# Feed-forward in four parts of 3, 3, 3 and 2 column blocks, with the hidden-activation buffer moved to phase-scoped pools and deeper weight staging

A Trainium2 kernel in Tile, reviewed for correctness before it was run.

## The reference

~~~python
import jax, jax.numpy as jnp
from jax import lax
import numpy as np
D_MODEL = 2048
BATCH = 1
SEQ = 256
DEPTH = 2
CHUNK = 64
EPS = 1e-6
N_EVEN = (DEPTH + 1) // 2
N_ODD = DEPTH // 2
GMLP_BLOCK = 128
A_HEADS = 8
A_HEAD_DIM = D_MODEL // 2 // A_HEADS
D_A = A_HEADS * A_HEAD_DIM
POOL_WINDOWS = (2, 4, 8, 16)
B_GROUPS = len(POOL_WINDOWS)
B_GROUP_DIM = D_MODEL // 2 // B_GROUPS
D_B = B_GROUPS * B_GROUP_DIM
C_HEADS = 16
Q_LORA = 512
KV_LORA = 512
NOPE_DIM = 128
ROPE_DIM = 64
V_DIM = 128
ROPE_THETA = 10000.0
Q_BLOCK = 128
D_FF = -(-8 * D_MODEL // (3 * 256)) * 256
kernel_name = "hybrid_gmlp_pool_mla_stream_trunk"
def rmsnorm(x, g):
    xf = x.astype(jnp.float32)
    y = xf * lax.rsqrt(jnp.mean(xf * xf, axis=-1, keepdims=True) + EPS)
    return (y * g.astype(jnp.float32)).astype(x.dtype)
def apply_rope(x, cos, sin):
    xf = x.astype(jnp.float32)
    half = x.shape[-1] // 2
    x1, x2 = xf[..., :half], xf[..., half:]
    return jnp.concatenate([x1 * cos - x2 * sin, x2 * cos + x1 * sin], axis=-1).astype(x.dtype)
def gmlp_mixer(uv, g_v, w_s, b_s):
    B_, S_, _ = uv.shape
    uv = jax.nn.gelu(uv)
    u, v = uv[..., :D_A], uv[..., D_A:]
    v = rmsnorm(v, g_v)
    nb = S_ // GMLP_BLOCK
    v = v.reshape(B_, nb, GMLP_BLOCK, A_HEADS, A_HEAD_DIM)
    pos_chunk = jnp.arange(GMLP_BLOCK) // CHUNK
    mask = (pos_chunk[None, :] <= pos_chunk[:, None]).astype(w_s.dtype)
    w = w_s * mask[None]
    mix = jnp.einsum('hts,bnshd->bnthd', w, v) + jnp.swapaxes(b_s, 0, 1)[None, None, :, :, None]
    return u * mix.reshape(B_, S_, D_A)
def multi_scale_pool(z, w_pool, scale):
    B_, S_, _ = z.shape
    zg = z.reshape(B_, S_, B_GROUPS, B_GROUP_DIM)
    cs = jnp.cumsum(zg.astype(jnp.float32), axis=1)
    cs = jnp.pad(cs, ((0, 0), (1, 0), (0, 0), (0, 0)))
    t1 = jnp.arange(1, S_ + 1)
    outs = []
    for g, win in enumerate(POOL_WINDOWS):
        c = cs[:, :, g]
        lo = jnp.pad(c, ((0, 0), (win - 1, 0), (0, 0)))[:, :S_]
        cnt = jnp.minimum(t1, win).astype(jnp.float32)[None, :, None]
        outs.append((c[:, 1:] - lo) / cnt)
    pooled = jnp.stack(outs, axis=2)
    d = (pooled - zg.astype(jnp.float32)).astype(z.dtype)
    y = jnp.einsum('bsgc,gcd->bsgd', d, w_pool).reshape(B_, S_, D_B)
    return y * scale
def mla(h, w_in_c, g_cq, g_ckv, w_uq, w_ukv, w_out_c, cos, sin):
    B_, S_, _ = h.shape
    p = h @ w_in_c
    c_q = p[..., :Q_LORA]
    c_kv = p[..., Q_LORA:Q_LORA + KV_LORA]
    k_rope = apply_rope(p[..., Q_LORA + KV_LORA:], cos, sin)
    q = (rmsnorm(c_q, g_cq) @ w_uq).reshape(B_, S_, C_HEADS, NOPE_DIM + ROPE_DIM)
    q_nope = q[..., :NOPE_DIM]
    q_rope = apply_rope(q[..., NOPE_DIM:], cos[:, None, :], sin[:, None, :])
    kv = (rmsnorm(c_kv, g_ckv) @ w_ukv).reshape(B_, S_, C_HEADS, NOPE_DIM + V_DIM)
    k_nope, v = kv[..., :NOPE_DIM], kv[..., NOPE_DIM:]
    nq = S_ // Q_BLOCK
    key_chunk = jnp.arange(S_) // CHUNK
    sm_scale = (NOPE_DIM + ROPE_DIM) ** -0.5
    def to_blocks(t):
        return jnp.moveaxis(t.reshape(B_, nq, Q_BLOCK, *t.shape[2:]), 1, 0)
    def attend(args):
        qn, qr, blk = args
        s = (jnp.einsum('bqhd,bkhd->bhqk', qn, k_nope)
             + jnp.einsum('bqhr,bkr->bhqk', qr, k_rope)).astype(jnp.float32) * sm_scale
        q_chunk = (blk * Q_BLOCK + jnp.arange(Q_BLOCK)) // CHUNK
        mask = key_chunk[None, :] <= q_chunk[:, None]
        s = jnp.where(mask[None, None], s, -jnp.inf)
        pr = jax.nn.softmax(s, axis=-1).astype(v.dtype)
        return jnp.einsum('bhqk,bkhd->bqhd', pr, v)
    o = lax.map(attend, (to_blocks(q_nope), to_blocks(q_rope), jnp.arange(nq)))
    o = jnp.moveaxis(o, 0, 1).reshape(B_, S_, C_HEADS * V_DIM)
    return o @ w_out_c
def swiglu(h, w_gate, w_up, w_down):
    return (jax.nn.silu(h @ w_gate) * (h @ w_up)) @ w_down
def setup_inputs(seed: int = 0) -> dict:
    key = jax.random.key(seed)
    ks = jax.random.split(key, 24)
    f32 = jnp.float32
    def w(k, shape, fan_in):
        return jax.random.normal(k, shape, f32) * (fan_in ** -0.5)
    def gain(k, shape):
        return 1.0 + 0.05 * jax.random.normal(k, shape, f32)
    return {
        'x': jax.random.normal(ks[0], (BATCH, SEQ, D_MODEL), f32),
        'g_mix': gain(ks[1], (DEPTH, D_MODEL)),
        'g_ffn': gain(ks[2], (DEPTH, D_MODEL)),
        'g_final': gain(ks[3], (D_MODEL,)),
        'w_in_ab': w(ks[4], (N_EVEN, D_MODEL, 2 * D_A + D_B), D_MODEL),
        'g_v': gain(ks[5], (N_EVEN, D_A)),
        'w_s': w(ks[6], (N_EVEN, A_HEADS, GMLP_BLOCK, GMLP_BLOCK), GMLP_BLOCK),
        'b_s': 1.0 + 0.1 * jax.random.normal(ks[7], (N_EVEN, A_HEADS, GMLP_BLOCK), f32),
        'w_pool': w(ks[8], (N_EVEN, B_GROUPS, B_GROUP_DIM, B_GROUP_DIM), B_GROUP_DIM),
        'pool_scale': 1.0 + 0.1 * jax.random.normal(ks[9], (N_EVEN, D_B), f32),
        'w_out_ab': w(ks[10], (N_EVEN, D_A + D_B, D_MODEL), D_A + D_B),
        'w_in_c': w(ks[11], (N_ODD, D_MODEL, Q_LORA + KV_LORA + ROPE_DIM), D_MODEL),
        'g_cq': gain(ks[12], (N_ODD, Q_LORA)),
        'g_ckv': gain(ks[13], (N_ODD, KV_LORA)),
        'w_uq': w(ks[14], (N_ODD, Q_LORA, C_HEADS * (NOPE_DIM + ROPE_DIM)), Q_LORA),
        'w_ukv': w(ks[15], (N_ODD, KV_LORA, C_HEADS * (NOPE_DIM + V_DIM)), KV_LORA),
        'w_out_c': w(ks[16], (N_ODD, C_HEADS * V_DIM, D_MODEL), C_HEADS * V_DIM),
        'w_gate': w(ks[17], (DEPTH, D_MODEL, D_FF), D_MODEL),
        'w_up': w(ks[18], (DEPTH, D_MODEL, D_FF), D_MODEL),
        'w_down': w(ks[19], (DEPTH, D_FF, D_MODEL), D_FF),
    }
def reference(x, g_mix, g_ffn, g_final, w_in_ab, g_v, w_s, b_s, w_pool, pool_scale, w_out_ab,
              w_in_c, g_cq, g_ckv, w_uq, w_ukv, w_out_c, w_gate, w_up, w_down):
    S_ = x.shape[1]
    pos = jnp.arange(S_, dtype=jnp.float32)
    inv_freq = ROPE_THETA ** (-jnp.arange(0, ROPE_DIM, 2, dtype=jnp.float32) / ROPE_DIM)
    ang = pos[:, None] * inv_freq[None, :]
    cos, sin = jnp.cos(ang), jnp.sin(ang)
    for layer in range(DEPTH):
        i = layer // 2
        h = rmsnorm(x, g_mix[layer])
        if layer % 2 == 0:
            p = h @ w_in_ab[i]
            a = gmlp_mixer(p[..., :2 * D_A], g_v[i], w_s[i], b_s[i])
            b = multi_scale_pool(p[..., 2 * D_A:], w_pool[i], pool_scale[i])
            mix = jnp.concatenate([a, b], axis=-1) @ w_out_ab[i]
        else:
            mix = mla(h, w_in_c[i], g_cq[i], g_ckv[i], w_uq[i], w_ukv[i], w_out_c[i], cos, sin)
        x = x + mix
        x = x + swiglu(rmsnorm(x, g_ffn[layer]), w_gate[layer], w_up[layer], w_down[layer])
    return rmsnorm(x, g_final)
_drawn_inputs = setup_inputs
def setup_inputs(seed=0):
    import zlib
    import numpy as np
    out = dict(_drawn_inputs(seed))
    spreads = {}
    factors = {'g_v': 3.106, 'g_cq': 8.0, 'g_ckv': 6.845}
    for name, (base, spread) in spreads.items():
        noise = np.random.default_rng([zlib.crc32(name.encode()), seed]).standard_normal(out[name].shape)
        drawn = base * np.exp(spread * noise) if base else spread * noise
        out[name] = __import__('jax').numpy.asarray(drawn.astype(out[name].dtype))
    for name, factor in factors.items():
        out[name] = (out[name] * factor).astype(out[name].dtype)
    return out
~~~

## The kernel before

This version passed the check below.

~~~python
from contextlib import ExitStack
import concourse.bass as bass
import concourse.tile as tile
from concourse import mybir
from concourse._compat import with_exitstack
from concourse.masks import make_identity
F32 = mybir.dt.float32
F32R = mybir.dt.float32r
AF = mybir.ActivationFunctionType
ALU = mybir.AluOpType
AX = mybir.AxisListType
P = 128
D = 2048
T = 256
KD = D // P
DFF = 5632
NF = DFF // P
PARTS = (4, 4, 3)
SEVEN = (2, 4, 6, 7)
EIGHT = tuple(j for j in range(KD // 2) if j not in SEVEN)
AHEAD = 2
EPS = 1e-6
NH = 16
SM = (128 + 64) ** -0.5
WIN = (2, 4, 8, 16)
SPLIT = 1024
@with_exitstack
def trunk(ctx: ExitStack, tc: tile.TileContext, a: dict, out: bass.AP):
    nc = tc.nc
    pool = lambda name, bufs, **kw: ctx.enter_context(tc.tile_pool(name=name, bufs=bufs, **kw))
    const = pool("const", 1)
    big = pool("big", 1)
    raws = pool("raws", 3)
    whs = pool("whs", 6)
    wls = pool("wls", 6)
    evs = pool("evs", 7)
    stat = pool("stat", 2)
    ps_mm = pool("ps_mm", 4, space=bass.MemoryType.PSUM)
    ps_sm = pool("ps_sm", 4, space=bass.MemoryType.PSUM)
    def stage(**bufs):
        st = ExitStack()
        return st, *(st.enter_context(tc.tile_pool(name=n, bufs=b)) for n, b in bufs.items())
    def ev(shape, dtype=F32):
        return evs.tile([P, *shape], dtype, name="ev")
    x = big.tile([P, 2, D], F32, name="x")
    xs = big.tile([P, KD, 2 * T], F32R, name="xs")
    pending = []
    gains = const.tile([P, a["gains"].shape[1]], F32, name="gains")
    nc.scalar.dma_start(out=gains, in_=a["gains"])
    cnt = const.tile([P, 16], F32, name="cnt")
    g_at = {}
    at = 0
    for name, n in GAINS:
        g_at[name] = at
        at += n
    def gain(name, i):
        return gains[:, g_at[name] + i:g_at[name] + i + 1]
    ones = const.tile([P, P], F32, name="ones")
    nc.vector.memset(ones, 1.0)
    ident = const.tile([P, P], F32, name="ident")
    make_identity(nc, ident)
    mhalf = const.tile([P, 2], F32, name="mhalf")
    nc.vector.memset(mhalf, -0.5)
    half = const.tile([P, 2], F32, name="half")
    nc.vector.memset(half, 0.5)
    warm = const.tile([P, 1], F32, name="warm")
    nc.scalar.activation(out=warm, in_=ones[:, 0:1], func=AF.Gelu_apprx_tanh)
    ps = ps_sm.tile([P, 512], F32, name="sm")
    for _ in range(10):
        nc.tensor.matmul(ps[:, :P], lhsT=ones, rhs=ones, start=True, stop=True)
    def split_weights(src, n):
        raw = raws.tile([P, 2 * SPLIT], F32, name="raw")
        nc.sync.dma_start(out=raw[:, :n], in_=src)
        return split_raw(raw, n)
    def split_raw(raw, n, step=SPLIT):
        parts = []
        for o in range(0, n, step):
            m = min(step, n - o)
            wh = whs.tile([P, SPLIT], F32R, name="wh")
            wl = wls.tile([P, SPLIT], F32R, name="wl")
            nc.scalar.activation(out=wh[:, :m], in_=raw[:, o:o + m], func=AF.Copy)
            nc.vector.tensor_tensor(out=wl[:, :m], in0=raw[:, o:o + m], in1=wh[:, :m].bitcast(F32), op=ALU.subtract)
            parts.append((wh, wl, m))
        return parts
    def column(w, nk, moving):
        ps = ps_mm.tile([P, 2 * T], F32, name="mm")
        k = 0
        for o in range(0, nk * P, 2 * SPLIT):
            n = min(2 * SPLIT, nk * P - o)
            for wh, wl, m in split_weights(w[:, o:o + n], n):
                for j in range(m // P):
                    product(ps, wh[:, j * P:(j + 1) * P], wl[:, j * P:(j + 1) * P], moving[:, k, :], k == 0, k == nk - 1)
                    k += 1
                    if k % 4 == 0:
                        next_pending()
        return ps
    def next_pending(n=1):
        for _ in range(min(n, len(pending))):
            pending.pop(0)()
    def product(ps, wh, wl, mv, first, last):
        if last and not first:
            nc.tensor.matmul(ps[:, :T], lhsT=wl, rhs=mv[:, :T], start=False, stop=False)
            nc.tensor.matmul(ps, lhsT=wh, rhs=mv, start=False, stop=True)
        else:
            nc.tensor.matmul(ps, lhsT=wh, rhs=mv, start=first, stop=False)
            nc.tensor.matmul(ps[:, :T], lhsT=wl, rhs=mv[:, :T], start=False, stop=last)
    def short_product(ps, wh, wl, mv, first, last):
        nc.tensor.matmul(ps[:, :T], lhsT=wh, rhs=mv[:, :T], start=first, stop=False)
        nc.tensor.matmul(ps[:, :T], lhsT=wh, rhs=mv[:, T:], start=False, stop=False)
        nc.tensor.matmul(ps[:, :T], lhsT=wl, rhs=mv[:, :T], start=False, stop=last)
    def columns(w, nk, nm, moving):
        per = (2 * SPLIT) // (nk * P)
        for m0 in range(0, nm, per):
            n = min(per, nm - m0)
            parts = split_weights(w[:, m0 * nk * P:(m0 + n) * nk * P], n * nk * P)
            for i in range(n):
                ps = ps_mm.tile([P, 2 * T], F32, name="mm")
                for k in range(nk):
                    o = (i * nk + k) * P
                    wh, wl, _ = parts[o // SPLIT]
                    s = slice(o % SPLIT, o % SPLIT + P)
                    short_product(ps, wh[:, s], wl[:, s], moving[:, k, :], k == 0, k == nk - 1)
                yield m0 + i, ps[:, :T]
    def gather_halves(ps):
        c = ev([T])
        nc.scalar.activation(out=c, in_=ps[:, T:], func=AF.Copy)
        s = ev([T])
        nc.vector.tensor_tensor(out=s, in0=ps[:, :T], in1=c, op=ALU.add)
        return s
    def split_into(dst, src, scale=None):
        if scale is None:
            nc.scalar.activation(out=dst[:, :T], in_=src, func=AF.Copy)
            nc.vector.tensor_tensor(out=dst[:, T:], in0=src, in1=dst[:, :T].bitcast(F32), op=ALU.subtract)
        else:
            nc.scalar.activation(out=dst[:, :T], in_=src, func=AF.Copy, scale=scale)
            nc.vector.scalar_tensor_tensor(out=dst[:, T:], in0=src, scalar=scale, in1=dst[:, :T].bitcast(F32),
                                           op0=ALU.mult, op1=ALU.subtract)
    def add_square(acc, src, first):
        if first:
            nc.scalar.activation(out=acc, in_=src, func=AF.Square)
        else:
            sq = ev([T])
            nc.scalar.activation(out=sq, in_=src, func=AF.Square)
            nc.vector.tensor_tensor(out=acc, in0=acc, in1=sq, op=ALU.add)
    def rstd_of(accs, n):
        ps = ps_sm.tile([P, 512], F32, name="sm")
        for t in range(2):
            for i, acc in enumerate(accs):
                nc.tensor.matmul(ps[:, t:t + 1], lhsT=acc[:, t * P:(t + 1) * P], rhs=ones[:, 0:1], start=i == 0, stop=i == len(accs) - 1)
        v = stat.tile([P, 2], F32, name="rstd_v")
        nc.vector.tensor_scalar(out=v, in0=ps[:, :2], scalar1=1.0 / n, scalar2=EPS, op0=ALU.mult, op1=ALU.add)
        tok = stat.tile([P, 2], F32, name="rtok")
        nc.gpsimd.tensor_tensor(out=tok, in0=v, in1=mhalf, op=ALU.pow)
        return tok
    def spread(tok):
        ps = ps_sm.tile([P, 512], F32, name="sm")
        for t in range(2):
            nc.tensor.matmul(ps[:, t * P:(t + 1) * P], lhsT=tok[:, t:t + 1].broadcast_to([P, P]), rhs=ident, start=True, stop=True)
        return ps[:, :T]
    def kept(ps, scale=1.0):
        r = qpool.tile([P, T], F32, name="rstd")
        nc.scalar.activation(out=r, in_=ps, func=AF.Copy, scale=scale)
        return r
    def token_product(ps, hi, lo, wh, wl, first, last):
        nc.tensor.matmul(ps, lhsT=hi, rhs=wh, start=first, stop=False)
        nc.tensor.matmul(ps, lhsT=hi, rhs=wl, start=False, stop=False)
        nc.tensor.matmul(ps, lhsT=lo, rhs=wh, start=False, stop=last)
    def block(parts, i):
        wh, wl, _ = parts[i // 2]
        s = slice(i % 2 * 512, i % 2 * 512 + 512)
        return wh[:, s], wl[:, s]
    def token_halves(nk, moving, evict, chunks):
        held = []
        for t in range(2):
            ps = ps_mm.tile([P, 512], F32, name="mm")
            for k in range(nk):
                if t == 0 and k % 4 == 0:
                    held.append(next(chunks))
                hi = moving[:, k, t * P:(t + 1) * P]
                lo = moving[:, k, T + t * P:T + (t + 1) * P]
                token_product(ps, hi, lo, *block(held[k // 4], k % 4), k == 0, k == nk - 1)
            evict(t, ps)
    def token_major(w, k0, nk, blocks, moving, evict, chunks=None):
        for c in blocks:
            pss = [ps_mm.tile([P, 512], F32, name="mm") for _ in range(2)]
            for i in range(0, nk, 4):
                if chunks is None:
                    parts = split_weights(w[c, :, (k0 + i) * 512:(k0 + i + 4) * 512], 2048)
                else:
                    parts = next(chunks)
                for k in range(i, i + 4):
                    wh, wl = block(parts, k - i)
                    for t in range(2):
                        hi = moving[:, k, t * P:(t + 1) * P]
                        lo = moving[:, k, T + t * P:T + (t + 1) * P]
                        token_product(pss[t], hi, lo, wh, wl, k == 0, k == nk - 1)
                next_pending(2)
            evict(c, pss)
    def turned(src, put):
        pt = ps_sm.tile([P, 512], F32, name="sm")
        for j in range(2):
            for t in range(2):
                o = j * T + t * P
                nc.tensor.transpose(pt[:, o:o + P], src(t, j), ident)
        put(pt)
    def into_trunk(w, k0, nk, moving, g, sums, chunks=None, scaled=None):
        def turn(m, src):
            def put(pt):
                for j in range(2):
                    split_into(xs[:, m + j, :], pt[:, j * T:(j + 1) * T], gain(g, m + j))
            def put_pair(pt):
                xg = ev([2, T])
                for j in range(2):
                    nc.scalar.activation(out=xg[:, j, :], in_=pt[:, j * T:(j + 1) * T], func=AF.Copy, scale=gain(g, m + j))
                seven = m // 2 in SEVEN
                if seven:
                    a11, a21, a12, a22 = xg[:, 0, :P], xg[:, 0, P:], xg[:, 1, :P], xg[:, 1, P:]
                    f = ev([3, P])
                    s1, s2, s4 = (f[:, i, :] for i in range(3))
                    nc.vector.tensor_tensor(out=s1, in0=a21, in1=a22, op=ALU.add)
                    nc.vector.tensor_tensor(out=s2, in0=s1, in1=a11, op=ALU.subtract)
                    nc.vector.tensor_tensor(out=a21, in0=a11, in1=a21, op=ALU.subtract)
                    nc.vector.tensor_tensor(out=s4, in0=a12, in1=s2, op=ALU.subtract)
                nc.scalar.activation(out=xs[:, m:m + 2, :T], in_=xg, func=AF.Copy)
                nc.vector.tensor_tensor(out=xs[:, m:m + 2, T:], in0=xg, in1=xs[:, m:m + 2, :T].bitcast(F32), op=ALU.subtract)
                if not seven:
                    return
                q = scaled["forms"][:, SEVEN.index(m // 2), :, :, :]
                nc.scalar.activation(out=q[:, 0, :, :], in_=f, func=AF.Copy)
                nc.vector.tensor_tensor(out=q[:, 1, :, :], in0=f, in1=q[:, 0, :, :].bitcast(F32), op=ALU.subtract)
            turned(src, put_pair if scaled else put)
        def turn_scaled(c):
            xn = []
            def two(m):
                for t in range(2 if m == 0 else 0):
                    e = ev([512])
                    nc.scalar.activation(out=e, in_=x[:, t, c * 512:(c + 1) * 512], func=AF.Copy, scale=scaled["by"][:, t:t + 1])
                    xn.append(e)
                turn(4 * c + m, lambda t, j: xn[t][:, (m + j) * P:(m + j + 1) * P])
            pending.extend([lambda: two(0), lambda: two(2)])
        def evict(c, pss):
            s = slice(c * 512, (c + 1) * 512)
            for t in range(2):
                nc.vector.tensor_tensor(out=x[:, t, s], in0=pss[t], in1=x[:, t, s], op=ALU.add)
            if g is None:
                return
            for t in range(2):
                sq = ev([512])
                nc.scalar.activation(out=sq, in_=x[:, t, s], func=AF.Square, accum_out=sums[:, t, c:c + 1])
            if g == "final":
                for t in range(2):
                    nc.vector.tensor_tensor(out=x[:, t, s], in0=x[:, t, s], in1=gfin[:, s], op=ALU.mult)
            elif scaled is None:
                for m in (4 * c, 4 * c + 2):
                    pending.append(lambda m=m: turn(m, lambda t, j: x[:, t, (m + j) * P:(m + j + 1) * P]))
            elif c == 2:
                scaled["by"], scaled["back"] = trunk_rstd(sums[:, :, :3], 1536, back=True)
                for b in range(3):
                    turn_scaled(b)
            elif c == 3:
                turn_scaled(3)
        if g != "final":
            token_major(w, k0, nk, range(4), moving, evict, chunks)
            return
        def finish(t, ps):
            s = slice(1536, 2048)
            y = x[:, t, s]
            nc.vector.tensor_tensor(out=y, in0=ps, in1=y, op=ALU.add)
            sq = ev([512])
            nc.scalar.activation(out=sq, in_=y, func=AF.Square, accum_out=sums[:, t, 3:4])
            v = stat.tile([P, 1], F32, name="rstd_s")
            nc.vector.tensor_reduce(out=v, in_=sums[:, t, :], axis=AX.X, op=ALU.add)
            nc.vector.tensor_scalar(out=v, in0=v, scalar1=1.0 / D, scalar2=EPS, op0=ALU.mult, op1=ALU.add)
            r = stat.tile([P, 1], F32, name="rtok")
            nc.gpsimd.tensor_tensor(out=r, in0=v, in1=mhalf[:, 0:1], op=ALU.pow)
            for c in (0, 2, 1, 3):
                z = x[:, t, c * 512:(c + 1) * 512]
                if c < 2:
                    nc.scalar.activation(out=z, in_=z, func=AF.Copy, scale=r)
                elif c == 2:
                    nc.vector.tensor_scalar(out=z, in0=z, scalar1=r, scalar2=None, op0=ALU.mult)
                else:
                    nc.vector.scalar_tensor_tensor(out=z, in0=z, scalar=r, in1=gfin[:, s], op0=ALU.mult, op1=ALU.mult)
                nc.sync.dma_start(out=out[:, t, c * 512:(c + 1) * 512], in_=z)
        token_major(w, k0, nk, range(3), moving, evict, chunks)
        token_halves(nk, moving, finish, chunks)
    def trunk_rstd(sums, n=D, back=False):
        v = stat.tile([P, 2], F32, name="rstd_s")
        nc.vector.tensor_reduce(out=v, in_=sums, axis=AX.X, op=ALU.add)
        nc.vector.tensor_scalar(out=v, in0=v, scalar1=1.0 / n, scalar2=EPS, op0=ALU.mult, op1=ALU.add)
        tok = stat.tile([P, 2], F32, name="rtok")
        nc.gpsimd.tensor_tensor(out=tok, in0=v, in1=mhalf, op=ALU.pow)
        if not back:
            return tok
        inv = stat.tile([P, 2], F32, name="rback")
        nc.gpsimd.tensor_tensor(out=inv, in0=v, in1=half, op=ALU.pow)
        return tok, inv
    def hidden():
        return big.tile([P, KD, 2 * T], F32R, name="hid")
    def forms():
        return big.tile([P, len(SEVEN), 2, 3, P], F32R, name="ckv")
    gfin = None
    def token_sums():
        return stat.tile([P, 2, 4], F32, name="tsum")
    vg = big.tile([P, 2, 1024], F32, name="ckv")
    vss = stat.tile([P, 2, 2], F32, name="vss")
    sums = big.tile([P, 8 + KD, T], F32, name="hid")
    acc, sq, xin = sums[:, :4, :], sums[:, 4:8, :], sums[:, 8:, :]
    pss = [[ps_mm.tile([P, 512], F32, name="mm") for t in range(2)] for c in range(2)]
    for k0 in range(0, KD, 2):
        raw = raws.tile([P, 2 * SPLIT], F32, name="raw")
        if k0 == 0:
            for k in range(2):
                nc.sync.dma_start(out=xin[:, k, :], in_=a["x"][:, k, :])
                for c in range(2 * k, 2 * k + 2):
                    nc.sync.dma_start(out=raw[:, c * 512:(c + 1) * 512], in_=a["w_v0"][0][:, c * 512:(c + 1) * 512])
        else:
            nc.sync.dma_start(out=xin[:, k0:k0 + 2, :], in_=a["x"][:, k0:k0 + 2, :])
            nc.sync.dma_start(out=raw, in_=a["w_v0"][k0 // 2])
        step = SPLIT if k0 else 512
        for k in (k0, k0 + 1):
            split_into(xs[:, k, :], xin[:, k, :], gain("mix0", k))
            parts = split_raw(raw[:, (k - k0) * 1024:(k - k0 + 1) * 1024], 1024, step)
            for c in range(2):
                wh, wl, _ = parts[c * 512 // step]
                s = slice(c * 512 % step, c * 512 % step + 512)
                for t in range(2):
                    hi = xs[:, k, t * P:(t + 1) * P]
                    lo = xs[:, k, T + t * P:T + (t + 1) * P]
                    nc.tensor.matmul(pss[c][t], lhsT=hi, rhs=wh[:, s], start=k == 0, stop=False)
                    nc.tensor.matmul(pss[c][t], lhsT=hi, rhs=wl[:, s], start=False, stop=False)
                    nc.tensor.matmul(pss[c][t], lhsT=lo, rhs=wh[:, s], start=False, stop=k == KD - 1)
        if k0 % 4 == 2:
            xk = xin[:, k0 - 2:k0 + 2, :]
            if k0 == 2:
                nc.scalar.activation(out=acc, in_=xk, func=AF.Square)
            else:
                nc.scalar.activation(out=sq, in_=xk, func=AF.Square)
                nc.vector.tensor_tensor(out=acc, in0=acc, in1=sq, op=ALU.add)
    nc.vector.tensor_tensor(out=acc[:, :2, :], in0=acc[:, :2, :], in1=acc[:, 2:, :], op=ALU.add)
    nc.vector.tensor_tensor(out=acc[:, 0, :], in0=acc[:, 0, :], in1=acc[:, 1, :], op=ALU.add)
    rtok = rstd_of([acc[:, 0, :]], D)
    rx = None
    for c in range(2):
        for t in range(2):
            s = slice(c * 512, (c + 1) * 512)
            nc.scalar.activation(out=vg[:, t, s], in_=pss[c][t], func=AF.Gelu_apprx_tanh, scale=rtok[:, t:t + 1])
            sq = ev([512])
            gone = nc.scalar.activation(out=sq, in_=vg[:, t, s], func=AF.Square, accum_out=vss[:, t, c:c + 1])
    with tc.issue_after(gone.ins):
        nc.scalar.dma_start(out=cnt, in_=a["cnt"])
        nc.scalar.dma_start(out=x, in_=a["xt"])
    vv = stat.tile([P, 2], F32, name="vv")
    nc.vector.tensor_tensor(out=vv, in0=vss[:, :, 0], in1=vss[:, :, 1], op=ALU.add)
    nc.vector.tensor_scalar(out=vv, in0=vv, scalar1=1.0 / 1024, scalar2=EPS, op0=ALU.mult, op1=ALU.add)
    vr = stat.tile([P, 2], F32, name="vr")
    nc.gpsimd.tensor_tensor(out=vr, in0=vv, in1=mhalf, op=ALU.pow)
    for t in range(2):
        nc.vector.tensor_scalar(out=vg[:, t, :], in0=vg[:, t, :], scalar1=vr[:, t:t + 1], scalar2=None, op0=ALU.mult)
    PAD = 16
    st, att, qpool = stage(att=1, qpool=2)
    pa = att.tile([P, 2, PAD + T], F32, name="pa")
    pb = att.tile([P, 2, PAD + T], F32, name="pb")
    nc.vector.memset(pa[:, :, :PAD], 0.0)
    nc.vector.memset(pb[:, :, :PAD], 0.0)
    ab = hidden()
    diff = big.tile([P, 4, 2 * T], F32R, name="sums")
    def pool_group(g, z):
        cur, step = z, 1
        for nxt in (pa, pb, pa, pb)[:g + 1]:
            nc.vector.tensor_tensor(out=nxt[:, :, PAD:], in0=cur[:, :, PAD:], in1=cur[:, :, PAD - step:PAD + T - step], op=ALU.add)
            cur, step = nxt, 2 * step
        win = WIN[g]
        d = att.tile([P, 2, T], F32, name="dd")
        nc.vector.scalar_tensor_tensor(out=d, in0=cur[:, :, PAD:], scalar=1.0 / win, in1=z[:, :, PAD:], op0=ALU.mult, op1=ALU.subtract)
        h = stat.tile([P, 2, 16], F32, name="head")
        for i in range(2):
            nc.vector.tensor_tensor(out=h[:, i, :win], in0=cur[:, i, PAD:PAD + win], in1=cnt[:, :win], op=ALU.mult)
            nc.vector.tensor_tensor(out=d[:, i, :win], in0=h[:, i, :win], in1=z[:, i, PAD:PAD + win], op=ALU.subtract)
            split_into(diff[:, 2 * (g % 2) + i, :], d[:, i, :])
    def pool_product(g):
        parts = split_weights(a["w_pool"][:, g * 512:(g + 1) * 512], 512)
        wh, wl, _ = parts[0]
        for i in range(2):
            ps = ps_mm.tile([P, 2 * T], F32, name="mm")
            for k in range(2):
                s = slice((i * 2 + k) * P, (i * 2 + k + 1) * P)
                short_product(ps, wh[:, s], wl[:, s], diff[:, 2 * (g % 2) + k, :], k == 0, k == 1)
            m = 2 * g + i
            split_into(ab[:, 8 + m, :], ps[:, :T], gain("pool", m))
    for g in range(4):
        z = qpool.tile([P, 2, PAD + T], F32, name="qn")
        nc.vector.memset(z[:, :, :PAD], 0.0)
        for i in range(2):
            ps = column(a["w_z0"][2 * g + i], KD, xs)
            if rx is None:
                rx = kept(spread(rtok))
            s = gather_halves(ps)
            nc.vector.tensor_tensor(out=z[:, i, PAD:], in0=s, in1=rx, op=ALU.mult)
        pool_group(g, z)
        if g:
            pool_product(g - 1)
    for m in range(8):
        wb = ev([2, P])
        nc.scalar.dma_start(out=wb, in_=a["w_s"][m])
        nc.gpsimd.memset(wb[64:128, 0, 0:64], 0.0)
        ps = column(a["w_u0"][m], KD, xs)
        if m == 1:
            pool_product(3)
        s = gather_halves(ps)
        nc.vector.tensor_tensor(out=s, in0=s, in1=rx, op=ALU.mult)
        u = ev([T])
        nc.scalar.activation(out=u, in_=s, func=AF.Gelu_apprx_tanh)
        mix = ps_sm.tile([P, 512], F32, name="sm")
        for t in range(2):
            nc.tensor.matmul(mix[:, t * P:(t + 1) * P], lhsT=vg[:, t, m * P:(m + 1) * P], rhs=wb[:, 0, :], start=True, stop=True)
        y = ev([T])
        for t in range(2):
            nc.vector.scalar_tensor_tensor(out=y[:, t * P:(t + 1) * P], in0=mix[:, t * P:(t + 1) * P], scalar=gain("v", m),
                                           in1=wb[:, 1, :], op0=ALU.mult, op1=ALU.add)
        nc.vector.tensor_tensor(out=y, in0=y, in1=u, op=ALU.mult)
        split_into(ab[:, m, :], y)
    st.close()
    sums, scaled = token_sums(), {"forms": forms()}
    into_trunk(a["w_o0"], 0, KD, ab, "ffn0", sums, scaled=scaled)
    def quad_seven(raw):
        sums = big.tile([P, 2048], F32, name="sums")
        sub = lambda out, p, q: nc.vector.tensor_tensor(out=out, in0=p, in1=q, op=ALU.subtract)
        b = [raw[:, i * 512:(i + 1) * 512] for i in range(4)]
        t1, t3, t2, t4 = (sums[:, i * 512:(i + 1) * 512] for i in range(4))
        sub(sums[:, :1024], raw[:, 512:1536], raw[:, :1024])
        parts = split_raw(raw[:, 1024:], 1024)
        nc.vector.tensor_tensor(out=t2, in0=t3, in1=b[0], op=ALU.add)
        sub(t4, b[3], t2)
        parts += split_raw(raw[:, :512], 512)
        parts += split_raw(sums[:, :1024], 1024)
        parts += split_raw(sums[:, 1024:], 1024)
        return dict(zip(("b22", "b21", "b11", "", "t1", "t3", "t2", "t4"), (block(parts, i) for i in range(8))))
    def quad_eight(raw, wl, high):
        parts = split_raw(raw, SPLIT)
        wh = high.tile([P, SPLIT], F32R, name="whx")
        nc.scalar.activation(out=wh, in_=raw[:, SPLIT:], func=AF.Copy)
        parts.append((wh, wl, SPLIT))
        return dict(zip(("b11", "b12", "b22", "b21"), (block(parts, i) for i in range(4))))
    def chunks_of(layer, low, high):
        wgu, wd = a[f"w_gu{layer}"], a[f"w_d{layer}"]
        todo = []
        at = 0
        for n in PARTS:
            for c in range(at, at + n):
                for j in range(KD // 2):
                    todo.append((wgu[c, j], "seven" if j in SEVEN else "eight"))
            for c in range(4):
                for i in range(0, 4 * n, 4):
                    todo.append((wd[c, :, (4 * at + i) * 512:(4 * at + i + 4) * 512], "plain"))
            at += n
        def load(src, kind):
            raw = raws.tile([P, 2 * SPLIT], F32, name="raw")
            nc.sync.dma_start(out=raw, in_=src)
            if kind != "eight":
                return raw, kind, None
            wl = low.tile([P, SPLIT], F32R, name="wlx")
            nc.scalar.activation(out=wl, in_=raw[:, SPLIT:], func=AF.Copy, scale=-1.0)
            nc.gpsimd.dma_start(out=wl, in_=src[:, SPLIT:], accum_op=ALU.add)
            return raw, kind, wl
        def split(raw, kind, wl):
            if kind == "plain":
                return split_raw(raw, 2 * SPLIT)
            return quad_seven(raw) if kind == "seven" else quad_eight(raw, wl, high)
        loaded, ready = [], []
        for n in range(len(todo)):
            while len(ready) <= AHEAD and (todo or loaded):
                while todo and len(loaded) < 2:
                    loaded.append(load(*todo.pop(0)))
                ready.append(split(*loaded.pop(0)))
            yield ready.pop(0)
    def feed_forward(layer, sums, scaled, g_next):
        forms = scaled["forms"]
        f = None
        after = token_sums()
        at = 0
        st, hds, low, high = stage(hds=2, low=2, high=1)
        chunks = chunks_of(layer, low, high)
        copy = lambda ps: (e := ev([512]), nc.scalar.activation(out=e, in_=ps, func=AF.Copy))[0]
        add = lambda out, p, q: nc.vector.tensor_tensor(out=out, in0=p, in1=q, op=ALU.add)
        for part, n in enumerate(PARTS):
            hid = hidden()
            for c in range(n):
                c11, c12, c21, c22 = (ps_mm.tile([P, 512], F32, name="mm") for _ in range(4))
                open_ = set()
                def sum_into(ps, left, right, last):
                    token_product(ps, *left, *right, id(ps) not in open_, last)
                    open_.add(id(ps))
                for j in range(KD // 2):
                    w = next(chunks)
                    lasting = j == KD // 2 - 1
                    x11, x21, x12, x22 = ((xs[:, k, t * P:(t + 1) * P], xs[:, k, T + t * P:T + (t + 1) * P])
                                          for k in (2 * j, 2 * j + 1) for t in range(2))
                    if j not in SEVEN:
                        for xk, bg, bu in (((x11, x21), "b11", "b12"), ((x12, x22), "b21", "b22")):
                            for x_t, pg, pu in ((xk[0], c11, c12), (xk[1], c21, c22)):
                                sum_into(pg, x_t, w[bg], False)
                                sum_into(pu, x_t, w[bu], pu is c22 and xk[0] is x12 and j == EIGHT[-1])
                    else:
                        if j == SEVEN[0]:
                            p1, p6, p5, p7 = (ps_sm.tile([P, 512], F32, name="sm") for _ in range(4))
                        q = forms[:, SEVEN.index(j)]
                        s1, s2, s4 = ((q[:, 0, i, :], q[:, 1, i, :]) for i in range(3))
                        sum_into(c11, x12, w["b21"], lasting)
                        sum_into(c12, s4, w["b22"], lasting)
                        sum_into(p1, x11, w["b11"], lasting)
                        sum_into(p5, s1, w["t1"], lasting)
                        sum_into(p7, x21, w["t3"], lasting)
                        sum_into(c21, x22, w["t4"], lasting)
                        sum_into(p6, s2, w["t2"], lasting)
                    if j == SEVEN[0] - 1:
                        next_pending(len(pending))
                    if j == EIGHT[-1]:
                        e22 = copy(c22)
                if f is None:
                    f = stat.tile([P, 2], F32, name="factor")
                    nc.vector.tensor_tensor(out=f, in0=trunk_rstd(sums), in1=scaled["back"], op=ALU.mult)
                e11, e12, e21, u2 = copy(c11), copy(c12), copy(c21), copy(p6)
                u4 = ev([512])
                add(e11, p1, e11)
                add(u2, p1, u2)
                add(u4, p5, u2)
                add(u2, p7, u2)
                add(e21, u2, e21)
                add(u2, p5, u2)
                add(e12, u4, e12)
                add(e22, u2, e22)
                hd = []
                for t, (g, u) in enumerate(((e11, e12), (e21, e22))):
                    nc.scalar.activation(out=g, in_=g, func=AF.Silu, scale=f[:, t:t + 1])
                    h = hds.tile([P, 512], F32, name="hd")
                    nc.vector.scalar_tensor_tensor(out=h, in0=u, scalar=f[:, t:t + 1], in1=g, op0=ALU.mult, op1=ALU.mult)
                    hd.append(h)
                for m in (0, 2):
                    def put(pt, hid=hid, m=4 * c + m):
                        pair = hid[:, m:m + 2, :]
                        src = pt.rearrange("p (j t) -> p j t", j=2)
                        nc.scalar.activation(out=pair[:, :, :T], in_=src, func=AF.Copy)
                        nc.vector.tensor_tensor(out=pair[:, :, T:], in0=src, in1=pair[:, :, :T].bitcast(F32), op=ALU.subtract)
                    pending.append(lambda m=m, hd=hd, put=put: turned(lambda t, j: hd[t][:, (m + j) * P:(m + j + 1) * P], put))
            final = part == len(PARTS) - 1
            if final and g_next == "final":
                nonlocal gfin
                gfin = big.tile([P, D], F32, name="sums")
                nc.scalar.dma_start(out=gfin, in_=a["g_final"].broadcast_to([P, D]))
            into_trunk(None, 0, 4 * n, hid, g_next if final else None, after, chunks)
            at += n
        st.close()
        return after
    sums = feed_forward(0, sums, scaled, "mix1")
    def rotated(s):
        y = ev([T])
        for f, t in ((slice(0, 64), slice(64, 128)), (slice(64, 128), slice(0, 64))):
            nc.vector.tensor_tensor(out=y[t], in0=s[f], in1=rope_s[f], op=ALU.mult)
        u = ev([T])
        nc.vector.tensor_tensor(out=u, in0=s, in1=rope_c, op=ALU.mult)
        return u, y
    os_ = hidden()
    cq = big.tile([P, 4, 2 * T], F32R, name="sums")
    ckv = big.tile([P, 4, 2 * T], F32R, name="ckv")
    st, att, qpool = stage(att=1, qpool=2)
    rope_c = att.tile([P, T], F32, name="rope_c")
    rope_s = att.tile([P, T], F32, name="rope_s")
    nc.scalar.dma_start(out=rope_c, in_=a["rope_c"])
    nc.scalar.dma_start(out=rope_s, in_=a["rope_s"])
    kz = att.tile([P, 2, T], F32, name="dd")
    nc.vector.memset(kz, 0.0)
    acc_kv = att.tile([P, T], F32, name="pa")
    rx = None
    for m in range(4):
        ps = column(a["w_ckv"][m], KD, xs)
        if m == 0:
            first, tok = ps, trunk_rstd(sums)
            continue
        if m == 1:
            rx = kept(spread(tok))
        for i, p in ((0, first), (1, ps)) if m == 1 else ((m, ps),):
            s = gather_halves(p)
            nc.vector.tensor_tensor(out=s, in0=s, in1=rx, op=ALU.mult)
            split_into(ckv[:, i, :], s, gain("ckv", i))
            add_square(acc_kv, s, i == 0)
    s = gather_halves(column(a["w_kr"], KD, xs))
    nc.vector.tensor_tensor(out=s, in0=s, in1=rx, op=ALU.mult)
    u, y = rotated(s)
    for b in range(4):
        r = slice(32 * b, 32 * b + 32)
        nc.vector.tensor_tensor(out=kz[r, b % 2, :], in0=u[r], in1=y[r], op=ALU.add)
    acc_q = att.tile([P, T], F32, name="pb")
    for m in range(4):
        ps = column(a["w_cq"][m], KD, xs)
        if m == 1:
            rkv_tok = rstd_of([acc_kv], 512)
        if m == 2:
            rkv = kept(spread(rkv_tok))
        s = gather_halves(ps)
        nc.vector.tensor_tensor(out=s, in0=s, in1=rx, op=ALU.mult)
        split_into(cq[:, m, :], s, gain("cq", m))
        add_square(acc_q, s, m == 0)
    kv = big.tile([P, 2 * NH * T], F32, name="xs")
    kn = kv[:, :NH * T].rearrange("p (h t) -> p h t", h=NH)
    vt = kv[:, NH * T:].rearrange("p (t c) -> p t c", t=2)
    for m, ps in columns(a["w_kn"], 4, NH, ckv):
        nc.vector.tensor_tensor(out=kn[:, m, :], in0=ps, in1=rkv, op=ALU.mult)
        if m == 2:
            tok = rstd_of([acc_q], 512)
        if m == 3:
            rqs = kept(spread(tok), SM)
    def evict_v1(c, pss):
        for t in range(2):
            nc.scalar.activation(out=vt[:, t, c * 512:(c + 1) * 512], in_=pss[t], func=AF.Copy, scale=rkv_tok[:, t:t + 1])
    token_major(a["w_v1"], 0, 4, range(4), ckv, evict_v1)
    def scores(h, qn, qr):
        ps = ps_sm.tile([P, 512], F32, name="sm")
        for t in range(2):
            o, n = (0, P) if t == 0 else (P, T)
            q = slice(t * P, (t + 1) * P)
            nc.tensor.matmul(ps[:, o:o + n], lhsT=qn[:, h % 2, q], rhs=kn[:, h, :n], start=True, stop=False)
            nc.tensor.matmul(ps[:, o:o + n], lhsT=qr[:, q], rhs=kz[:, h % 2, :n], start=False, stop=True)
        nc.vector.memset(ps[:64, 64:128], -3.0e38)
        nc.vector.memset(ps[:64, 320:384], -3.0e38)
        mx = stat.tile([P, 2], F32, name="mx")
        nc.vector.tensor_reduce(out=mx[:, 0:1], in_=ps[:, 0:P], axis=AX.X, op=ALU.max, negate=True)
        nc.vector.tensor_reduce(out=mx[:, 1:2], in_=ps[:, P:P + T], axis=AX.X, op=ALU.max, negate=True)
        pr = att.tile([P, 384], F32, name=("pa", "pb")[h % 2])
        sm = stat.tile([P, 2], F32, name="sm")
        nc.scalar.activation(out=pr[:, 0:P], in_=ps[:, 0:P], func=AF.Exp, bias=mx[:, 0:1], accum_out=sm[:, 0:1])
        nc.scalar.activation(out=pr[:, P:384], in_=ps[:, P:384], func=AF.Exp, bias=mx[:, 1:2], accum_out=sm[:, 1:2])
        rs = stat.tile([P, 2], F32, name="rsum")
        nc.vector.reciprocal(out=rs, in_=sm)
        nc.scalar.activation(out=pr[:, 0:P], in_=pr[:, 0:P], func=AF.Copy, scale=rs[:, 0:1])
        nc.scalar.activation(out=pr[:, P:384], in_=pr[:, P:384], func=AF.Copy, scale=rs[:, 1:2])
        return pr
    def transposed(pr):
        pt = ps_sm.tile([P, 512], F32, name="sm")
        for i in range(3):
            nc.tensor.transpose(pt[:, i * P:(i + 1) * P], pr[:, i * P:(i + 1) * P], ident)
        prt = ev([384])
        nc.scalar.activation(out=prt, in_=pt[:, :384], func=AF.Copy)
        return prt
    def values(h, prt):
        o = ps_sm.tile([P, 512], F32, name="sm")
        nc.tensor.matmul(o[:, :T], lhsT=vt[:, 0, h * P:(h + 1) * P], rhs=prt[:, 0:T], start=True, stop=False)
        nc.tensor.matmul(o[:, P:T], lhsT=vt[:, 1, h * P:(h + 1) * P], rhs=prt[:, T:384], start=False, stop=True)
        split_into(os_[:, h, :], o[:, :T])
    q_tiles = columns(a["w_q"], 4, 24, cq)
    queries, probs = {}, {}
    for p in range(10):
        if p < 8:
            qn = qpool.tile([P, 2, T], F32, name="qn")
            qr = qpool.tile([P, T], F32, name="qr")
        prt = {}
        for i in range(3):
            if p < 8:
                m, ps = next(q_tiles)
                if i < 2:
                    nc.vector.tensor_tensor(out=qn[:, i, :], in0=ps, in1=rqs, op=ALU.mult)
                else:
                    s = ev([T])
                    nc.vector.tensor_tensor(out=s, in0=ps, in1=rqs, op=ALU.mult)
                    u, y = rotated(s)
                    nc.vector.tensor_tensor(out=qr, in0=u, in1=y, op=ALU.add)
                    queries[p] = qn, qr
            if i < 2 and p >= 2:
                prt[i] = transposed(probs.pop(2 * p - 4 + i))
            if i < 2 and 1 <= p < 9:
                probs[2 * p - 2 + i] = scores(2 * p - 2 + i, *queries[p - 1])
            if i > 0 and p >= 2:
                values(2 * p - 4 + i - 1, prt[i - 1])
    st.close()
    sums, scaled = token_sums(), {"forms": forms()}
    xs = big.tile([P, KD, 2 * T], F32R, name="xs")
    into_trunk(a["w_o1"], 0, KD, os_, "ffn1", sums, scaled=scaled)
    feed_forward(1, sums, scaled, "final")
GAINS = [("mix0", 16), ("mix1", 16), ("ffn0", 16), ("ffn1", 16), ("v", 8), ("pool", 8), ("cq", 4), ("ckv", 4)]
def _laid_out(i):
    import numpy as np
    def tiles(w):
        k, m = w.shape
        return np.ascontiguousarray(w.reshape(k // P, P, m // P, P).transpose(2, 1, 0, 3))
    def rows(w):
        return np.ascontiguousarray(tiles(w).transpose(1, 0, 2, 3).reshape(P, -1))
    def wide(w):
        k, m = w.shape
        return np.ascontiguousarray(w.reshape(k // P, P, m // 512, 512).transpose(2, 1, 0, 3).reshape(m // 512, P, -1))
    def flat(t):
        return t.reshape(t.shape[0], P, -1)
    def gain(v):
        return v.reshape(-1, P).T
    o = {}
    o["x"] = np.ascontiguousarray(i["x"][0].T.reshape(KD, P, T).transpose(1, 0, 2))
    parts = {"mix0": i["g_mix"][0], "mix1": i["g_mix"][1], "ffn0": i["g_ffn"][0], "ffn1": i["g_ffn"][1],
             "v": i["g_v"][0], "pool": i["pool_scale"][0], "cq": i["g_cq"][0], "ckv": i["g_ckv"][0]}
    o["gains"] = np.ascontiguousarray(np.concatenate([gain(parts[n]) for n, _ in GAINS], axis=1))
    w = i["w_in_ab"][0]
    o["w_u0"], o["w_v0"], o["w_z0"] = flat(tiles(w[:, :1024])), w[:, 1024:2048], flat(tiles(w[:, 2048:]))
    b = np.broadcast_to(i["b_s"][0][:, None, :], (8, P, P))
    o["w_v0"] = np.ascontiguousarray(o["w_v0"].reshape(KD // 2, 2, P, 1024).transpose(0, 2, 1, 3).reshape(KD // 2, P, -1))
    o["w_s"] = np.ascontiguousarray(np.stack([i["w_s"][0].transpose(0, 2, 1), b], axis=2))
    o["w_pool"] = np.ascontiguousarray(np.concatenate([rows(i["w_pool"][0, g]) for g in range(4)], axis=1))
    o["w_o0"] = wide(i["w_out_ab"][0])
    o["g_final"] = i["g_final"][None, :]
    o["xt"] = np.ascontiguousarray(i["x"][0].reshape(2, P, D).transpose(1, 0, 2))
    w = i["w_in_c"][0]
    o["w_cq"], o["w_ckv"] = flat(tiles(w[:, :512])), flat(tiles(w[:, 512:1024]))
    o["w_kr"] = flat(tiles(np.concatenate([w[:, 1024:1056]] * 2 + [w[:, 1056:]] * 2, axis=1)))[0]
    w = i["w_uq"][0].reshape(512, NH, 192)
    cols = []
    for p in range(8):
        cols += [w[:, 2 * p, :128], w[:, 2 * p + 1, :128], *(w[:, h, f:f + 32] for f in (128, 160) for h in (2 * p, 2 * p + 1))]
    o["w_q"] = rows(np.concatenate(cols, axis=1))
    w = i["w_ukv"][0].reshape(512, NH, 256)
    o["w_kn"] = rows(w[:, :, :128].reshape(512, -1))
    o["w_v1"] = wide(w[:, :, 128:].reshape(512, -1))
    o["w_o1"] = wide(i["w_out_c"][0])
    for l in range(2):
        g, u = (i[n][l].reshape(KD // 2, 2, P, DFF // 512, 512) for n in ("w_gate", "w_up"))
        o[f"w_gu{l}"] = np.ascontiguousarray(np.stack([g[:, 0], u[:, 0], u[:, 1], g[:, 1]]).transpose(3, 1, 2, 0, 4)).reshape(DFF // 512, KD // 2, P, -1)
        o[f"w_d{l}"] = wide(i["w_down"][l])
    t = np.arange(T, dtype=np.float32)
    inv = np.float32(10000.0) ** (-np.arange(0, 64, 2, dtype=np.float32) / np.float32(64))
    ang = (t[:, None] * inv[None, :]).astype(np.float32).T
    o["rope_c"] = np.ascontiguousarray(np.tile(np.cos(ang), (4, 1)))
    o["rope_s"] = np.ascontiguousarray(np.concatenate([np.sin(ang)] * 2 + [-np.sin(ang)] * 2))
    o["cnt"] = np.ascontiguousarray(np.broadcast_to(1.0 / np.arange(1, 17, dtype=np.float32), (P, 16)))
    return o
def kernel(**inputs):
    import numpy as np
    import concourse.bacc as bacc
    from concourse.bass_utils import run_bass_kernel_spmd
    laid = _laid_out({k: np.asarray(v) for k, v in inputs.items()})
    nc = bacc.Bacc("TRN2", target_bir_lowering=False, num_devices=1)
    arrays, args = {}, {}
    for name, v in laid.items():
        arrays[f"in_{name}"] = v
        args[name] = nc.dram_tensor(f"in_{name}", v.shape, mybir.dt.from_np(v.dtype), kind="ExternalInput").ap()
    out = nc.dram_tensor("out_0", (P, 2, D), F32, kind="ExternalOutput").ap()
    with tile.TileContext(nc) as tc:
        trunk(tc, args, out)
    r = run_bass_kernel_spmd(nc, [arrays], core_ids=[0])
    y = r.results[0]["out_0"]
    return np.ascontiguousarray(y.transpose(1, 0, 2).reshape(1, T, D))
~~~

## The change

The hidden buffer used to sit in the permanent `big` pool at 16 k-blocks for the whole kernel. It now lives in a pool named `held`, opened separately for the first mixer, each feed-forward and the attention layer. Cutting the feed-forward into parts of at most three column blocks shrinks its hidden tile to 12 k-blocks. The 8 KiB per partition this frees goes to a third `wlx` slot and a second `whx` slot, so weight preparation can run further ahead of the matmuls.

~~~diff
--- before.py
+++ after.py
@@ -14,9 +14,9 @@
 T = 256
 KD = D // P
 DFF = 5632
 NF = DFF // P
-PARTS = (4, 4, 3)
+PARTS = (3,3,3,2)
 SEVEN = (2, 4, 6, 7)
 EIGHT = tuple(j for j in range(KD // 2) if j not in SEVEN)
 AHEAD = 2
 EPS = 1e-6
@@ -294,18 +294,19 @@
             return tok
         inv = stat.tile([P, 2], F32, name="rback")
         nc.gpsimd.tensor_tensor(out=inv, in0=v, in1=half, op=ALU.pow)
         return tok, inv
-    def hidden():
-        return big.tile([P, KD, 2 * T], F32R, name="hid")
+    def hidden(pool, n=KD):
+        return pool.tile([P, n, 2 * T], F32R, name="hid")
     def forms():
         return big.tile([P, len(SEVEN), 2, 3, P], F32R, name="ckv")
     gfin = None
     def token_sums():
         return stat.tile([P, 2, 4], F32, name="tsum")
+    held, held_pool = stage(held=1)
     vg = big.tile([P, 2, 1024], F32, name="ckv")
     vss = stat.tile([P, 2, 2], F32, name="vss")
-    sums = big.tile([P, 8 + KD, T], F32, name="hid")
+    sums = held_pool.tile([P, 8 + KD, T], F32, name="hid")
     acc, sq, xin = sums[:, :4, :], sums[:, 4:8, :], sums[:, 8:, :]
     pss = [[ps_mm.tile([P, 512], F32, name="mm") for t in range(2)] for c in range(2)]
     for k0 in range(0, KD, 2):
         raw = raws.tile([P, 2 * SPLIT], F32, name="raw")
@@ -362,9 +363,9 @@
     pa = att.tile([P, 2, PAD + T], F32, name="pa")
     pb = att.tile([P, 2, PAD + T], F32, name="pb")
     nc.vector.memset(pa[:, :, :PAD], 0.0)
     nc.vector.memset(pb[:, :, :PAD], 0.0)
-    ab = hidden()
+    ab = hidden(held_pool)
     diff = big.tile([P, 4, 2 * T], F32R, name="sums")
     def pool_group(g, z):
         cur, step = z, 1
         for nxt in (pa, pb, pa, pb)[:g + 1]:
@@ -422,8 +423,9 @@
         split_into(ab[:, m, :], y)
     st.close()
     sums, scaled = token_sums(), {"forms": forms()}
     into_trunk(a["w_o0"], 0, KD, ab, "ffn0", sums, scaled=scaled)
+    held.close()
     def quad_seven(raw):
         sums = big.tile([P, 2048], F32, name="sums")
         sub = lambda out, p, q: nc.vector.tensor_tensor(out=out, in0=p, in1=q, op=ALU.subtract)
         b = [raw[:, i * 512:(i + 1) * 512] for i in range(4)]
@@ -478,14 +480,14 @@
         forms = scaled["forms"]
         f = None
         after = token_sums()
         at = 0
-        st, hds, low, high = stage(hds=2, low=2, high=1)
+        st, held_pool, hds, low, high = stage(held=1, hds=2, low=3, high=2)
         chunks = chunks_of(layer, low, high)
         copy = lambda ps: (e := ev([512]), nc.scalar.activation(out=e, in_=ps, func=AF.Copy))[0]
         add = lambda out, p, q: nc.vector.tensor_tensor(out=out, in0=p, in1=q, op=ALU.add)
         for part, n in enumerate(PARTS):
-            hid = hidden()
+            hid = hidden(held_pool, 4 * PARTS[0])
             for c in range(n):
                 c11, c12, c21, c22 = (ps_mm.tile([P, 512], F32, name="mm") for _ in range(4))
                 open_ = set()
                 def sum_into(ps, left, right, last):
@@ -559,9 +561,10 @@
             nc.vector.tensor_tensor(out=y[t], in0=s[f], in1=rope_s[f], op=ALU.mult)
         u = ev([T])
         nc.vector.tensor_tensor(out=u, in0=s, in1=rope_c, op=ALU.mult)
         return u, y
-    os_ = hidden()
+    held, held_pool = stage(held=1)
+    os_ = hidden(held_pool)
     cq = big.tile([P, 4, 2 * T], F32R, name="sums")
     ckv = big.tile([P, 4, 2 * T], F32R, name="ckv")
     st, att, qpool = stage(att=1, qpool=2)
     rope_c = att.tile([P, T], F32, name="rope_c")
@@ -674,8 +677,9 @@
     st.close()
     sums, scaled = token_sums(), {"forms": forms()}
     xs = big.tile([P, KD, 2 * T], F32R, name="xs")
     into_trunk(a["w_o1"], 0, KD, os_, "ffn1", sums, scaled=scaled)
+    held.close()
     feed_forward(1, sums, scaled, "final")
 GAINS = [("mix0", 16), ("mix1", 16), ("ffn0", 16), ("ffn1", 16), ("v", 8), ("pool", 8), ("cq", 4), ("ckv", 4)]
 def _laid_out(i):
     import numpy as np
~~~

## The check

The check is the build for the chip, then a run in the instruction-level simulator with its race detector on. The run must end, and the outputs must be finite and agree with the reference within bounds. The ways it can end:

A. it passes
B. a data race: two accesses to the same memory (SBUF, PSUM or DRAM) that nothing orders, a PSUM bank conflict among them
C. a semaphore race: a wait that different increments can meet, or an increment or clear that is not ordered with a wait and can change what the wait sees
D. deadlock or hang: instructions wait on each other for ever, whether the build finds the cycle, the simulator stops, or the run times out
E. NaN or inf turns up in an output or on the way
F. wrong values: finite, but they differ from the reference by more than the check allows
G. a read of memory that was never written or still holds another tile's data, or an access out of bounds
H. the build refuses the kernel: no space, an operand or instruction that the hardware rules do not allow, or a check of the builder such as low-precision accumulation
I. the chip stops the program with an error

## The review, before the run

**Space, the first risk.** All figures are bytes per partition.
- Before: `hid` 32768 in `big`, plus `hds` 2×2048, `low` 2×4096 and `high` 1×4096, which makes 49152.
- After, in the feed-forward: `4 * PARTS[0]` = 12 blocks × 512 × 4 = 24576, plus 4096, 12288 and 8192, again 49152.
- In the mixer and attention phases `held` is 32768, exactly what left `big`, under the same `att` and `qpool`. The `xin`/`acc` tile (24576) shares that slot by its tag.
- The peak is therefore unchanged, near 209 KB. The Trainium skill's SBUF page gives about 208 KiB (212992) usable.

**Pool nesting.**
- `held` opens before `att`/`qpool`; `st.close()` runs before `held.close()`, so closing is last-in first-out.
- The feed-forward opens all four pools in one stack and closes them together.
- The stage call returns five values for five names. All three `hidden` calls pass a pool. `held` inside `token_halves` is a separate local.

**Closing while deferred work remains.** This place deserves the least trust, because `pending` closures outlive calls.
- After `into_trunk(a["w_o0"], ...)` and the `w_o1` twin, the leftovers are the two `turn_scaled(3)` closures. They read `x`, `ev` tiles and `scaled["by"]`, and write `xs` and `forms`. None touches `ab` or `os_`.
- After `feed_forward(0)` the leftovers are the two `mix1` turns of c=3, which read `x` and write `xs`. None touches `hid` or `hd`.
- `column` pops one at k=4 and one at k=8, before it reads `xs` blocks 12 to 15.

**Last column's puts against their readers.** At the end of a part, two closures still have to write `hid` blocks 4(n−1) to 4n−1.
- `token_major` reads blocks 0–3, then runs `next_pending(2)`, then reads the next four.
- For n=3 the late blocks are 8–11. For n=2 they are 4–7, read at i=4 right after the pop.
- Only n=1 would read too early, and no part has n=1.
- Blocks of earlier columns are flushed at `j == SEVEN[0] - 1` of the next column.
- The last part fills 8 of 12 blocks and reads 8, so nothing unwritten is read.

**Chunk stream.** `chunks_of` and `feed_forward` walk the same `PARTS`, which sum to 11.
- Each part yields 8n gate/up chunks, then 4n plain ones.
- The normal path consumes 4 blocks × n chunks. The final path takes 3n in `token_major` and n in `token_halves`.
- The down-projection slice `(4 * at + i) * 512` advances with `at` up to block 44. The generator is fully consumed before `st.close()`.

**Reuse of memory between phases.** The new `held`/`low` slots lie where `ab`, `os_` or attention tiles lay.
- Every reader of those tiles is emitted before the close, so first writes (the ACT copy into `wl`, the puts into `hid`) wait only on earlier code.
- The accumulating DMA into `wl` follows that ACT copy on the same tile.
- Between parts the one-slot `hid` is first rewritten at column 1, after all down-projection matmuls of the previous part were emitted.

**Deadlock.** `low` and `high` only gained slots, which removes waits. `whs`, `wls`, `evs`, `hds` and both PSUM pools are unchanged, and the pattern per column and per part is the same. No reader of a closing pool depends on a slot released only by later code.

**PSUM.** Four `mm` and four `sm` banks are used as before. `open_` is rebuilt per column, so each bank's first matmul still starts its group. No accumulation group crosses a part boundary.

**`gfin`.** It shares the `sums` tag with `quad_seven`. It is allocated after the last part's gate/up chunks are consumed, so the last `quad_seven` is already emitted.

**Numerics.** Four additions into `x` replace three, a rounding-level change. `f`, the row sums and the gain handling are unchanged. `final` follows `len(PARTS) - 1`.

Chances: A 88, B 2, C 1, D 3, E 0.5, F 1.5, G 1.5, H 2, I 0.5.

Forecast: A

## The result

The version passed the check. It also gave the right result on a Trainium2 chip.

## An earlier try

An earlier version of this change read memory that it had not written, or went out of bounds:

~~~text
RuntimeError: Attempt to read data for sbuf tensor hid_7328 (id: 1248) accessed memory that's potentially conflicting with
  - hid_6321 (line 299, id: 1071)
~~~

From that version to this one:

~~~diff
--- before.py
+++ after.py
@@ -15,7 +15,7 @@
 KD = D // P
 DFF = 5632
 NF = DFF // P
-PARTS = (2,2,2,2,2,1)
+PARTS = (3,3,3,2)
 SEVEN = (2, 4, 6, 7)
 EIGHT = tuple(j for j in range(KD // 2) if j not in SEVEN)
 AHEAD = 2
~~~

## Which parts matter

Each of these was run through the same check:

- the change without its part at lines 18 to 18 (from `PARTS = (4, 4, 3)`) of the kernel before: was refused by the build ("ValueError: Not enough space for pool "high" with 8 kb per partition, max_allocated=0 in MemoryType.SB. There was 3.34375 kb per partition left /   Pool allocated at kernel.py:42 /   line 747, in kernel: trunk(tc, args, out)")

## Why

**The last column's deferred writes.** This place decides the case. After each column, two closures that write `hid` go into `pending`. They run either at `if j == SEVEN[0] - 1` (j = 1) of the next column, or at `next_pending(2)` inside `token_major`. That call stands after the matmuls of a group of four blocks:

- At i = 0 the matmuls read `moving[:, 0..3]`, and only then are two closures popped.
- With n = 3, columns 0 and 1 have been flushed during columns 1 and 2. The two late closures write blocks 8–11, are popped after i = 0, and are read at i = 8. A whole group lies between.
- With n = 2, the late closures write blocks 4–7, are popped after i = 0, and are read at i = 4. This still holds, with nothing to spare.
- With n = 1, the late closures write blocks 0–3, which the i = 0 matmuls read before any pop.

The earlier try ended in `PARTS = (2,2,2,2,2,1)` and differs from the passing version only in that line. The simulator refused a read of `hid_7328` that conflicted with `hid_6321`. Both carry the name `hid`, and line 299 is the tile line of `hidden`.

This fits n = 1. A tile takes its slot at its first write, `held` has one slot, and the code reads the new `hid` before writing any of it. The message does not print the trip or the layer, so the link to the last part rests on reading the code.

**Space.** In the feed-forward the scoped pools need, per partition:

- `hid`: 12 blocks × 2 KiB = 24 KiB
- `hds`: 4 KiB
- `low`: 3 × 4 = 12 KiB
- `high`: 2 × 4 = 8 KiB

The sum is 48 KiB. Before, it was 32 + 4 + 8 + 4, also 48.

The run without the `PARTS` line keeps `4 * PARTS[0]` at 16 blocks, so the sum is 56 KiB. The build refused `high`, which wanted 8 kb with 3.34375 kb left. Shrinking `hid` by 8 KiB lets `high` fit and leaves the same 3.34 kb over. The deeper `low` and `high` therefore depend on the smaller first part.

`4 * PARTS[0]` also sizes every part's tile, so no later part may be larger than the first. With (2,3,3,3), blocks 8–11 would fall outside the tile. Not run.

**Pool lifetimes.** `held.close()` follows `into_trunk` for `w_o0` and `w_o1`. By then every matmul on `ab` or `os_` has been emitted. The closures left in `pending` belong to `turn_scaled(3)`: they read `x` and copies in `ev`, and write `xs` and `forms`. A leftover closure that touched `ab` or `os_` after the close could have broken this. Not run.

**Chunk stream.** `chunks_of` and `feed_forward` loop over the same `PARTS`, which sum to 11. In `chunks_of`, `at` advances by n and picks the down-projection slices; `feed_forward` advances its own `at` but never reads it. The same loop order and the counts per part keep the chunks and `hid` blocks matched.

**Numerics.** The down projection is added into `x` in four parts instead of three. The check accepted that.

**Not settled.** No run changed `low` or `high` alone, so the evidence does not separate their effects. Nor does it show whether the change is faster.

## On a chip

This version also gave the right result on a Trainium2 chip, so for that run the simulator's pass was borne out. One rule bears on code that both versions share: the accumulating DMA into `wl` reads its destination and writes it later, and the Trainium skill's page "DMA: Bandwidth & Descriptors" says that nothing holds the bytes in between and tells the author to wait for the earlier DMA's semaphore. That point rests on the skill page and the `accum_op=ALU.add` line; no chip timing is shown.

## The review in hindsight

The review was right, and the step that decided it is "Only n=1 would read too early, and no part has n=1." It came from setting the place of `next_pending(2)` against the block numbers for n = 3 and n = 2. The earlier try, whose last part has n = 1, failed with a read of `hid` that conflicted with an older `hid`, as that step predicts.

The space account also held: it found 49152 bytes before and after. The run without the `PARTS` line fits the same sum. One weakness is that the peak, "near 209 KB", was stated without listing the permanent pools behind it. The argument that the total does not change carried the point instead.

The review did not say that `4 * PARTS[0]` is safe only while no later part is larger than the first.

## What to carry to other kernels

When a loop's trip count changes and writes are queued to run later, work out for the smallest trip count which blocks are still queued when the consumer starts, and whether the pop stands before or after the first read. Here two trips left no spare group and still passed, while the earlier try that ended in a one-trip part failed. When a smaller buffer pays for deeper ones, add up the pools per phase: with the buffer left at its old size, the build refused the last pool.
